# A change to a kernel

A Trainium2 kernel in raw Bass. Each change is traced through the code before it is run; then its result is given, and at the end why.

## The inputs

From the reference program:

~~~python
D_MODEL = 2048
BATCH = 1
SEQ = 512
DEPTH = 1
DEC_BATCH = 1
DEC_SEQ = 32
PAST_LEN = 256
CHUNK = 64
N_META = 16
MIX_WIDTH = D_MODEL
HEAD_DIM = 128
ATTN_WIDTH = MIX_WIDTH // 2
CONV_WIDTH = MIX_WIDTH - ATTN_WIDTH
N_HEADS = ATTN_WIDTH // HEAD_DIM
CONV_GROUP = 128
CONV_K = 3
D_FF = ((8 * D_MODEL // 3 + 255) // 256) * 256
IN_WIDTH = 3 * ATTN_WIDTH + 3 * CONV_WIDTH
SPLITS = [ATTN_WIDTH, 2 * ATTN_WIDTH, 3 * ATTN_WIDTH, 3 * ATTN_WIDTH + CONV_WIDTH, 3 * ATTN_WIDTH + 2 * CONV_WIDTH]
Q_BLOCK = 128
EPS = 1e-6
SB_SCALE = HEAD_DIM ** -0.5
kernel_name = "hymba_stickbreak_shortconv_stream_step"
_drawn_inputs = setup_inputs
def setup_inputs(seed: int = 0) -> dict:
    key = jax.random.key(seed)
    ks = jax.random.split(key, 20)
    f32 = jnp.float32
    def nrm(k, shape, scale):
        return jax.random.normal(k, shape, f32) * scale
    def gain(k, shape):
        return 1.0 + 0.05 * jax.random.normal(k, shape, f32)
    return {
        "x_prompt": nrm(ks[0], (BATCH, SEQ, D_MODEL), 1.0),
        "x_sample": nrm(ks[1], (DEC_BATCH, DEC_SEQ, D_MODEL), 1.0),
        "cache_k": nrm(ks[2], (DEPTH, DEC_BATCH, PAST_LEN, N_HEADS, HEAD_DIM), 1.0),
        "cache_v": nrm(ks[3], (DEPTH, DEC_BATCH, PAST_LEN, N_HEADS, HEAD_DIM), 1.0),
        "state_conv": nrm(ks[4], (DEPTH, DEC_BATCH, CONV_K - 1, CONV_WIDTH), 1.0),
        "meta": nrm(ks[5], (N_META, D_MODEL), 1.0),
        "w_in": nrm(ks[6], (DEPTH, D_MODEL, IN_WIDTH), D_MODEL ** -0.5),
        "w_out": nrm(ks[7], (DEPTH, MIX_WIDTH, D_MODEL), MIX_WIDTH ** -0.5),
        "conv_w": nrm(ks[8], (DEPTH, CONV_K, CONV_WIDTH), CONV_K ** -0.5),
        "g_pre_mix": gain(ks[9], (DEPTH, D_MODEL)),
        "g_post_mix": gain(ks[10], (DEPTH, D_MODEL)),
        "g_attn_out": gain(ks[11], (DEPTH, ATTN_WIDTH)),
        "g_conv_out": gain(ks[12], (DEPTH, CONV_WIDTH)),
        "g_pre_ffn": gain(ks[13], (DEPTH, D_MODEL)),
        "g_post_ffn": gain(ks[14], (DEPTH, D_MODEL)),
        "w_gate": nrm(ks[15], (DEPTH, D_MODEL, D_FF), D_MODEL ** -0.5),
        "w_up": nrm(ks[16], (DEPTH, D_MODEL, D_FF), D_MODEL ** -0.5),
        "w_down": nrm(ks[17], (DEPTH, D_FF, D_MODEL), D_FF ** -0.5),
    }
def setup_inputs(seed=0):
    import zlib
    import numpy as np
    out = dict(_drawn_inputs(seed))
    spreads = {}
    factors = {}
    for name, (base, spread) in spreads.items():
        noise = np.random.default_rng([zlib.crc32(name.encode()), seed]).standard_normal(out[name].shape)
        drawn = base * np.exp(spread * noise) if base else spread * noise
        out[name] = __import__('jax').numpy.asarray(drawn.astype(out[name].dtype))
    for name, factor in factors.items():
        out[name] = (out[name] * factor).astype(out[name].dtype)
    return out
~~~

## The kernel

This version passes the check below. Parts that the changes do not touch are left out, as marked.

~~~python
from contextlib import ExitStack
import concourse.bass as bass
from concourse import mybir
F32 = mybir.dt.float32
F32R = mybir.dt.float32r
ALU = mybir.AluOpType
ACT = mybir.ActivationFunctionType
P = 128
EPS = 1e-6
def build_layer(nc, x_prompt, x_sample, cache_k, cache_v, state_conv, meta, w_in, w_out, conv_w,
                g_pre_mix, g_post_mix, g_attn_out, g_conv_out, g_pre_ffn, g_post_ffn,
                w_gate, w_up, w_down,
                y_prompt, y_sample, new_k_prompt, new_v_prompt, new_conv_prompt,
                new_k_sample, new_v_sample, new_conv_sample, h_scratch):
    D = x_prompt.shape[2]
    SEQ = x_prompt.shape[1]
    NMETA = meta.shape[0]
    TP = NMETA + SEQ
    TS = x_sample.shape[1]
    T = TP + TS
    HALF = T // 2
    LATE = slice(NMETA, T)
    LHALF = (T - NMETA) // 2
    KC = D // P
    HEADS = cache_k.shape[3]
    GROUPS = conv_w.shape[2] // P
    PAST = cache_k.shape[2]
    DFF = w_gate.shape[2]
    TAIL = TP % P
    MAIN = TP - TAIL
    QB = MAIN // P
    SCALE = float(P) ** -0.5
    assert ((T - NMETA) % 4, QB, TAIL, TS, PAST, HEADS, GROUPS) == (0, 4, 16, 32, 2 * P, 8, 8)
    TK = 8
    LEAD = 3
    SLOTS = 4
    PAIR_T = 12
    IN_T = PAIR_T * (HEADS + GROUPS) // 2
    OUT_T = 2 * KC
    FB = 4
    NFB = DFF // P // FB
    FF_T = FB * 4 + KC // 2
# ... lines 43 to 45 left out
    T_OUT = IN_T
    T_FF = IN_T + OUT_T
# ... lines 48 to 52 left out
    BNN = BTT + TAIL
    ZW = BNN + TS
# ... lines 55 to 59 left out
    C_PREFFN, C_POSTFFN = 88, 104
    NCOL = 120
    with ExitStack() as ctx:
        def sb(name, shape, dt=F32):
            return ctx.enter_context(nc.sbuf_tensor(name, shape, dt))
        def sem(name):
            return ctx.enter_context(nc.semaphore(name))
        act_hi = sb("act_hi", [P, KC, T], F32R)
        act_lo = sb("act_lo", [P, KC, T], F32R)
        wide = sb("wide", [P, KC * T])
        wide_c = wide[:, :].rearrange("p (c t) -> p c t", c=KC)
        misc = sb("misc", [P, KC * T])
# ... lines 72 to 76 left out
        rstd = sb("rstd", [P, T])
        buf_g = sb("buf_g", [P, T])
        buf_e = sb("buf_e", [P, T])
        ff_hi = sb("ff_hi", [P, FB, T], F32R)
        ff_lo = sb("ff_lo", [P, FB, T], F32R)
        ident = sb("ident", [P, P])
        neg1_r = sb("neg1", [P, P], F32R)
        neg1 = neg1_r[:, :].bitcast(F32)
# ... lines 85 to 89 left out
        at = 0
        qT, at = carve(at, 564)
        kT, at = carve(at, 564)
        vT, at = carve(at, 564)
        vtok_f, at = carve(at, 2 * 6 * P)
        ktok_f, at = carve(at, 6 * P)
        soft, at = carve(at, ZW)
        relu, at = carve(at, ZW)
        kc_tok_f, at = carve(at, 2 * P)
        kcT, at = carve(at, 2 * P)
        vc_f, at = carve(at, 2 * P)
        uext, at = carve(at, TP + TS + 4)
        ulast_f, at = carve(at, 4 * GROUPS)
        assert at <= KC * T
        vtok = vtok_f.rearrange("p (b j d) -> p b j d", b=2, j=6)
        ktok = ktok_f.rearrange("p (j d) -> p j d", j=6)
        kc_tok = kc_tok_f.rearrange("p (j d) -> p j d", j=2)
        vc = vc_f.rearrange("p (j d) -> p j d", j=2)
        ulast = ulast_f.rearrange("p (a g) -> p a g", a=4)
# ... lines 109 to 120 stand in the diff
        acc = [ps[:, 2 * s:2 * s + 2, 0:HALF] for s in range(2)]
        acc_late = [ps[:, 2 * s:2 * s + 2, 0:LHALF] for s in range(2)]
        def x_bank(c, j):
            n = P if j < QB else TAIL + TS
            return ps[:, 2 + 2 * (c % 3) + j // 3, (j % 3) * P:(j % 3) * P + n]
        bank_a, bank_b, bank_c, bank_d = (ps[:, 4 + j, :] for j in range(4))
        score_banks = [bank_a, bank_b, bank_c]
        x_loaded = [[sem(f"x_loaded{j}_{h}") for h in range(3)] for j in range(QB + 1)]
        cols_loaded = sem("cols_loaded")
        const_ready = sem("const_ready")
        pool_step = sem("pool_step")
        cols_turned = sem("cols_turned")
        cols_ready = sem("cols_ready")
        x_turned = sem("x_turned")
        h_left = sem("h_left")
        h_right = sem("h_right")
        x_hi_ready = sem("x_hi_ready")
        x_ready = sem("x_ready")
# ... lines 139 to 145 stand in the diff
        ms_log = sem("ms_log")
        rstd_ready = sem("rstd_ready")
        w_loaded = [sem(f"w_loaded{j}") for j in range(2)]
# ... lines 149 to 173 left out
        e_ready = sem("e_ready")
        w_made = sem("w_made")
        w_ready = sem("w_ready")
# ... lines 177 to 182 stand in the diff
        n2_log = sem("n2_log")
        norm_ready = sem("norm_ready")
        mixed = sem("mixed")
# ... lines 186 to 242 left out
        def round_weights(phase, k):
            t = tile_no(phase, k)
            nc.scalar.wait_ge(w_loaded[k % 2], 16 * loads_of(phase, k))
            if not known(t) or t >= SLOTS:
                nc.scalar.wait_ge(*tile_used(phase, k - SLOTS))
            nc.scalar.copy(w_hi[:, k % SLOTS, :], raw_slot(k)).then_inc(hi_ready, 1)
        def rest_of_weights(phase, k):
            t = tile_no(phase, k)
            nc.vector.wait_ge(hi_ready, t + 1)
            nc.vector.tensor_tensor(w_lo[:, k % SLOTS, :], raw_slot(k),
                                    w_hi[:, k % SLOTS, :].bitcast(F32),
                                    ALU.subtract).then_inc(lo_ready, 1)
        def multiply(slot, nk, width, col, x_hi, x_lo, x_at, out, ks, first, last):
            half = out.shape[2]
            token = T - 2 * half
            hi = w_hi[:, slot, :].rearrange("p (k n) -> p k n", k=nk)
            lo = w_lo[:, slot, :].rearrange("p (k n) -> p k n", k=nk)
            for k in ks:
                for w, x, begins, ends in ((hi, x_hi, first and k == 0, False), (hi, x_lo, False, False),
                                           (lo, x_hi, False, last and k == nk - 1)):
                    for h in range(2):
                        mm = nc.tensor.matmul(out[:, h, :], w[:, k, col:col + width],
                                              x[:, x_at + k, token + h * half:token + (h + 1) * half],
                                              start=begins, stop=ends)
            return mm
# ... lines 268 to 273 left out
        h_scr = h_scratch
        @block.sync
        def _(sp):
            xp = x_prompt[0]
            def load_x(h):
                f = slice(x_parts[h] * P, x_parts[h + 1] * P)
                sp.dma_start(x_tok[0][0:NMETA, f], meta[:, f]).then_inc(x_loaded[0][h], 16)
                sp.dma_start(x_tok[0][NMETA:P, f], xp[0:P - NMETA, f]).then_inc(x_loaded[0][h], 16)
                for j in range(1, QB):
                    sp.dma_start(x_tok[j][:, f], xp[j * P - NMETA:(j + 1) * P - NMETA, f])\
                      .then_inc(x_loaded[j][h], 16)
                sp.dma_start(x_tok[QB][0:TAIL, f], xp[SEQ - TAIL:SEQ, f]).then_inc(x_loaded[QB][h], 16)
                sp.dma_start(x_tok[QB][TAIL:TAIL + TS, f], x_sample[0][:, f]).then_inc(x_loaded[QB][h], 16)
            def load(phase, k, src):
                t = tile_no(phase, k)
                if not known(t) or t >= 2:
                    sp.wait_ge(lo_ready, t - 1)
                dst = raw_slot(k).rearrange("p (k n) -> p k n", k=src.shape[-2])
                sp.dma_start(dst, src).then_inc(w_loaded[k % 2], 16)
            def load_pair(p, bases):
                phase = (PAIR_T, p, 0)
                q = 2 * (p if bases[0] < 3 * AW else p - HEADS // 2)
                for k in range(PAIR_T):
                    u, c, half = k // 6, k % 6 // 2, k % 2
# ... lines 298 to 302 left out
            phase0 = (PAIR_T, 0, 0)
            def load_first(k):
                u, c, half = k // 6, k % 6 // 2, k % 2
                load(phase0, k, w_in_v[:, TK * half:TK * (half + 1),
                                       HEAD_COLS[c] + u * P:HEAD_COLS[c] + (u + 1) * P])
            load_x(0)
            load_first(0)
# ... lines 310 to 321 stand in the diff
                load_pair(r + 1, HEAD_COLS)
            with sp.Fori(HEADS // 2, (HEADS + GROUPS) // 2) as p:
                load_pair(p, CONV_COLS)
            def load_out(q):
                at_col = q * 2 * P
                for k in range(4):
                    load((4, q, T_OUT), k, w_out_v[:, TK * (k % 2):TK * (k % 2 + 1),
                                                   bass.ds(at_col + k // 2 * P, P)])
            for q in range(2):
                load_out(q)
            sp.wait_ge(mixed, HEADS + GROUPS)
            sp.wait_ge(conv_stored, 32)
# ... lines 334 to 341 stand in the diff
            with sp.Fori(0, NFB) as b:
                phase = (FF_T, b, T_FF)
                for k in range(4 * FB):
                    f, src = k // 4, (w_gate_v, w_up_v)[k % 4 // 2]
                    load(phase, k, src[:, TK * (k % 2):TK * (k % 2 + 1), bass.ds(b * FB * P + f * P, P)])
                for m in range(KC // 2):
                    load(phase, 4 * FB + m, w_down_v[:, bass.ds(b, 1), :, 2 * P * m:2 * P * (m + 1)]
                         .rearrange("p b k n -> p (b k) n"))
            for c in range(KC):
                s, f = c % 4, slice(c * P, (c + 1) * P)
                sp.wait_ge(y_copied, c + 1)
                sp.dma_start(y_prompt[0][:, f].rearrange("(j p) n -> p j n", p=P), y_tok[:, s, 0:QB, :])\
                  .then_inc(y_stored[s], 16)
                sp.dma_start(y_sample[0][:, f], y_tok[0:TS, s, QB, :]).then_inc(y_stored[s], 16)
            for s in range(4):
                sp.wait_ge(y_stored[s], 32 * (KC // 4))
        @block.tensor
        def _(pe):
# ... lines 360 to 377 stand in the diff
                    points[2 * half + 1]()
# ... lines 379 to 386 stand in the diff
                        pe.wait_ge(h_left, c - 2)
                        pe.wait_ge(h_right, c - 2)
                    if c == 2:
                        pe.wait_ge(cols_ready, 1)
                    for j in range(QB + 1):
                        if c in x_parts:
                            pe.wait_ge(x_loaded[j][x_parts.index(c)], 32 if j in (0, QB) else 16)
# ... lines 394 to 399 stand in the diff
                        pe.wait_ge(lo_ready, k // TK + 1)
                    pe.wait_ge(x_ready, k + 1)
                    mm = multiply(k // TK, TK, P, 0, act_hi, act_lo, k // TK * TK, acc[0], [k % TK],
                                  k < TK, k >= TK)
                    if k % TK == TK - 1:
                        mm.then_inc((first_used, chunk_done)[k // TK], 1)
            pe.wait_ge(h_left, KC)
            pe.wait_ge(h_right, KC)
            def input_sums():
                pe.wait_ge(diag_ready, 1)
                for j in range(QB + 1):
                    n = P if j < QB else TAIL + TS
                    mm = nc.tensor.matmul((bank_a, bank_b)[j // 4][:, j % 4 * P:j % 4 * P + n], neg1[0:n, :],
                                          buf_e[0:n, j * P:j * P + n], start=j % 4 == 0, stop=True,
                                          skip_group_check=True)
                mm.then_inc(ms_ready, 1)
            def row_sums(r):
                pe.wait_ge(sq_added, (KC - 1) * r)
                for part, x in enumerate((buf_g[:, LATE], squares[(KC - 1) % 2])):
                    if part:
                        pe.wait_ge(sq_made, KC * r)
                    for h, bank in enumerate((bank_a, bank_b)):
                        mm = nc.tensor.matmul(bank[:, 0:LHALF], neg1[:, :], x[:, h * LHALF:(h + 1) * LHALF],
                                              start=part == 0, stop=part == 1)
                mm.then_inc(ms_ready, 1)
            def into(out, w, x, start=False):
                return nc.tensor.matmul(out, w, x, start=start, stop=True, skip_group_check=True)
            def scores(a):
# ... lines 428 to 444 left out
                into(bank_c[0:TS, BNN - B2:ZW - B2], kT[:, TP:T], qT[:, TP:T]).then_inc(z_ready, 1)
            def exponents(a):
# ... lines 447 to 458 left out
                for j in range(1, QB):
                    n = MAIN - j * P
                    for i in range(j):
                        end = key_block_at[i] % 512 + MAIN - i * P
# ... lines 463 to 470 left out
                spread(BC - B2, TS, 2, neg1[0:TS, :], relu[0:TS, BNN:ZW]).then_inc(e_ready, 1)
            def attend(a, par, bank_free):
# ... lines 473 to 481 left out
                for j in range(QB):
                    into(bank_c[:, 0:TAIL], v[:, j, :], soft[:, BT + j * TAIL:BT + (j + 1) * TAIL],
                         start=j == 0)
                into(bank_c[:, 0:TAIL], v[0:TAIL, QB, :], soft[0:TAIL, BTT:BNN])
                for j in range(2):
# ... lines 487 to 495 stand in the diff
                    bank = bank_d
                into(bank[:, 256:256 + T - MAIN], neg1[:, :], buf_e[:, MAIN:T], start=True)\
                    .then_inc(n2_ready, 1)
            def turn_cache(i, *bank_free):
                pe.wait_ge(kc_loaded, 16 * (i + 1))
                pe.wait_ge(*bank_free)
                for j in range(2):
                    mm = turn(bank_d[:, j * P:(j + 1) * P], kc_tok[:, j, :], P)
                mm.then_inc(kc_turned, 1)
            def turn_main(src, done, copied, bank_free):
                pe.wait_ge(*copied)
                pe.wait_ge(*bank_free)
                for j in range(QB):
                    mm = turn(bank_d[:, j * P:(j + 1) * P], src[:, j * P:(j + 1) * P], P)
                mm.then_inc(done, 1)
            def turn_ends(i):
                pe.wait_ge(k_copied, i + 1)
                for j, src in enumerate((vT, kT)):
# ... lines 514 to 523 stand in the diff
                    if has_attention:
                        scores(a)
                    if has_norm:
                        norm_main(n, ends_copied, i)
                def after_half_of_k():
                    if not has_attention:
# ... lines 530 to 532 left out
                at_point = {
# ... lines 534 to 536 left out
                    11: lambda: turn_main(kT, k_turned, (chunk_copied, 3 * i + 2),
                                          (o_copied, i) if has_attention else (v_copied, i + 1)),
                }
                if has_norm:
                    at_point[4] = lambda: norm_ends(n)
                if has_attention:
                    at_point[1] = lambda: turn_ends(a)
# ... lines 544 to 552 stand in the diff
                    def after_first_tile():
                        scores(last)
                        norm_main(last - 1, ends_copied, HEADS)
                    at_point = {1: lambda: turn_ends(last), 2: after_first_tile,
                                4: lambda: norm_ends(last - 1), 7: lambda: exponents(last),
                                9: lambda: attend(last, last % 2, (n2_log, last))}
                else:
                    at_point = {6: lambda: norm_main(i - 1, n2_log, i - 1), 8: lambda: norm_ends(i - 1)}
# ... lines 561 to 567 stand in the diff
                for u in range(2):
                    head(p, u, 2 * p + u, True, True)
            for u in range(2):
                group(HEADS // 2, u, HEADS + u, first_pair=True)
            with pe.Fori(HEADS // 2 + 1, (HEADS + GROUPS) // 2) as p:
# ... lines 573 to 575 left out
            def last_norm_and_rows():
                norm_main(HEADS + GROUPS - 1, n2_log, HEADS + GROUPS - 1)
                norm_ends(HEADS + GROUPS - 1, bank_c)
                pe.wait_ge(u_ends, GROUPS)
                turn(bank_a[0:4 * GROUPS, 0:P], ulast_f, P).then_inc(ulast_turned, 1)
            def mix_chunk(c):
                return mix_split[c // TK], c % TK + 1
            def two_chunks(tile0, x_wait, lag, between):
                for c in range(KC + lag):
                    for j, k in ((0, c), (1, c - lag)):
                        if not 0 <= k < KC:
                            continue
                        if k % TK == 0:
                            pe.wait_ge(lo_ready, tile0 + 2 * j + k // TK + 1)
                        if j == 0:
                            pe.wait_ge(*x_wait(c))
                        mm = multiply(2 * j + k // TK, TK, P, 0, act_hi, act_lo, k // TK * TK, acc_late[j],
                                      [k % TK], k < TK, k >= TK)
                        if k % TK == TK - 1:
                            mm.then_inc((first_used, chunk_done)[k // TK], 1)
# ... lines 596 to 602 stand in the diff
            row_sums(1)
            def ffn_block(b, first):
                phase = (FF_T, b, T_FF)
# ... lines 606 to 612 left out
                for m in range(KC // 2):
                    k = 4 * FB + m
                    pe.wait_ge(lo_ready, tile_no(phase, k) + 1)
                    for ks in ((range(FB - 1), range(FB - 1, FB)) if m == 0 else (range(FB),)):
                        for o in range(2):
                            no = ch + 2 * FB + 2 * m + o
                            if ks[0] == 0:
                                pe.wait_ge(chunk_copied, no - 1)
                            for kk in ks:
                                if m == 0 and o == 0:
                                    pe.wait_ge(ff_ready, b * FB + kk + 1)
                                mm = multiply(k % SLOTS, FB, P, o * P, *hidden, 0, acc_late[o], [kk],
                                              True, True)
                            if ks[-1] == FB - 1:
                                mm.then_inc(chunk_done, 1)
# ... lines 628 to 631 left out
            for c in range(KC):
# ... lines 633 to 636 left out
                for j in range(QB + 1):
                    n = P if j < QB else TS
                    at_t = NMETA + j * P
                    mm = turn(ps[0:n, 2 * s + j // 3, (j % 3) * P:(j % 3 + 1) * P],
                              resid[:, c, at_t:at_t + n], P)
                mm.then_inc(y_turned, 1)
        @block.scalar
        def _(act):
            A = nc.scalar.activation
# ... lines 646 to 661 left out
            def make_rstd(r):
# ... lines 663 to 666 left out
                if r:
                    A(out.rearrange("p (h t) -> p h t", h=2), ps[:, 4:6, 0:LHALF], ACT.Ln,
                      scale=-1.0 / D, bias=eps[:, 0:1]).then_inc(ms_log, 1)
# ... lines 670 to 674 left out
                A(out, out, ACT.Exp, scale=-0.5).then_inc(rstd_ready, 1)
            def norm_log_main(n):
                act.wait_ge(n1_ready, n + 1)
                A(buf_e[:, 0:MAIN], bank_d[:, 0:MAIN], ACT.Ln, scale=-1.0 / P, bias=eps[:, 0:1])\
                    .then_inc(n1_log, 1)
            def norm_finish(n, bank=bank_d):
# ... lines 681 to 684 left out
                A(buf_e[:, :], buf_e[:, :], ACT.Exp, scale=-0.5).then_inc(norm_ready, 1)
# ... lines 686 to 693 left out
            def soft_finish(a):
                act.wait_ge(abs_ready, a + 1)
                A(soft, soft, ACT.Exp, scale=-1.0).then_inc(exp_ready, 1)
                act.wait_ge(exp_ready, a + 1)
                A(soft, soft, ACT.Ln, bias=1.0).then_inc(log_ready, 1)
            def softplus_high(a):
                act.wait_ge(sp_ready, a + 1)
                A(sp_hi, relu, ACT.Copy).then_inc(sp_hi_ready, 1)
            def weights_of(a):
                act.wait_ge(e_ready, a + 1)
                for bank, at_z, n in parts:
                    last = A(soft[:, at_z:at_z + n], bank[:, 0:n], ACT.Exp)
                last.then_inc(w_made, 1)
            def square_mix(src, n, ready):
                act.wait_ge(*ready)
# ... lines 709 to 714 stand in the diff
                out = squares[par]
                if len(src.shape) == 3:
                    out = out.rearrange("p (h t) -> p h t", h=2)
                A(out, src, ACT.Square).then_inc(sq_made, 1)
            for at_col, rows in ((C_STATE, state_conv[0, 0]), (C_CONVW, conv_w[0]),
# ... lines 720 to 723 left out
                act.dma_start(col_rows[at_col:at_col + rows.shape[0], :], rows).then_inc(cols_loaded, 16)
            def square_x(h, j):
                n = P if j < QB else TAIL + TS
                k = (QB + 1) * h + j
                for part in ((0, 1), (2,))[h]:
                    act.wait_ge(x_loaded[j][part], 32 if j in (0, QB) else 16)
                if k >= 2:
                    act.wait_ge(x_squared, k - 1)
                A(squares_out[0:n, k % 2, :],
                  x_tok[j][0:n, h * D // 2:(h + 1) * D // 2], ACT.Square,
                  accum_out=sq_sums[0:n, h, j:j + 1]).then_inc(x_squared, 1)
            act.wait_ge(const_ready, 4)
# ... lines 736 to 750 stand in the diff
                    act.wait_ge(cols_ready, 1)
                act.wait_ge(h_left, c + 1)
                act.wait_ge(h_right, c + 1)
                A(act_hi[:, c, :], h_ring[:, s, :], ACT.Copy, scale=cols[:, C_PREMIX + c:C_PREMIX + c + 1])\
# ... lines 755 to 761 left out
            def head(p, u, i, has_attention, has_norm):
                a, n = i - 1, i - 2
                for s in range(6):
                    if s == 1 and has_attention:
                        soft_finish(a)
                        if has_norm:
                            norm_finish(n)
                    round_weights((PAIR_T, p, 0), 6 * u + s + LEAD)
# ... lines 770 to 775 stand in the diff
                        if has_attention:
                            soft_begin(a)
                    if s == 1:
                        if not has_attention:
                            make_rstd(0)
                        if has_attention:
# ... lines 782 to 792 left out
            def group(p, u, i, first_pair=False):
                last = HEADS - 1
                for s in range(6):
# ... lines 796 to 799 left out
                    if first_pair and u == 0:
# ... lines 801 to 803 left out
                        if s == 1:
                            softplus_high(last)
                            act.wait_ge(ends_copied, HEADS)
# ... lines 807 to 833 left out
            end = HEADS + GROUPS
            def mix_high(c):
                act.wait_ge((first_used, chunk_done)[c // TK], 3 * end)
                act.wait_ge(mixed, c + 1)
                nc.scalar.copy(act_hi[:, c, LATE], wide_c[:, c, LATE]).then_inc(mix_hi, 1)
# ... lines 839 to 854 left out
            act.dma_start(new_conv_sample[0, 0].rearrange("a (g p) -> (a g) p", p=P),
                          rows[2 * GROUPS:4 * GROUPS, :]).then_inc(conv_stored, 16)
# ... lines 857 to 864 left out
            act.wait_ge(mixed, end)
# ... lines 866 to 870 left out
            for c in range(KC):
                act.wait_ge(*h2_made(c))
                A(act_hi[:, c, LATE], resid[:, c, LATE], ACT.Copy,
                  scale=cols[:, c + C_PREFFN:c + C_PREFFN + 1]).then_inc(f_hi, 1)
# ... lines 875 to 878 left out
            def ffn_block(b, first, last):
                phase = (FF_T, b, T_FF)
                ch = b * FF_CH + CH_FF
                for k in range(FF_T):
# ... lines 883 to 885 left out
                    if f < FB and k % 4 == 1:
# ... lines 887 to 890 left out
                        A(buf_e[:, LATE], buf_g[:, LATE], ACT.Exp, scale=-1.0).then_inc(e_neg, 1)
                    if f < FB and k % 4 == 3:
                        act.wait_ge(chunk_copied, ch + 2 * f + 2)
                        nc.scalar.copy(ff_hi[:, f, LATE], buf_g[:, LATE]).then_inc(ff_hi_ready, 1)
# ... lines 895 to 913 left out
        def _(dve):
            V = nc.vector
            def column(at_col):
                return cols[:, bass.ds(at_col, 1)] if not known(at_col) else cols[:, at_col:at_col + 1]
            def in_halves(x):
# ... lines 919 to 935 stand in the diff
                V.tensor_copy(ktok[0:TAIL, QB, :], bank_d[0:TAIL, P:2 * P])
                V.tensor_copy(vtok[0:TS, par, QB + 1, :], bank_d[0:TS, 2 * P:3 * P])
                V.tensor_copy(ktok[0:TS, QB + 1, :], bank_d[0:TS, 3 * P:4 * P]).then_inc(ends_copied, 1)
# ... lines 939 to 941 left out
            def softplus_rest(a):
                dve.wait_ge(sp_hi_ready, a + 1)
                V.tensor_tensor(sp_lo, relu, sp_hi.bitcast(F32), ALU.subtract).then_inc(sp_split, 1)
            def outputs(a):
                dve.wait_ge(o_ready, a + 1)
                V.tensor_copy(buf_g[:, 0:MAIN], bank_d[:, 0:MAIN])
                V.tensor_copy(buf_g[:, MAIN:T], bank_c[:, 0:T - MAIN]).then_inc(o_copied, 1)
            def conv(g):
                dve.wait_ge(u_ends, g + 1)
                taps = [column(g + C_CONVW + GROUPS * j) for j in range(3)]
                for j in range(3):
                    if j:
                        dve.wait_ge(conv_step, 4 * g + j)
                    for to, n, at_u in ((0, TP, 0), (TP, TS, TP + 2)):
# ... lines 956 to 958 left out
                        else:
                            last = V.scalar_tensor_tensor(out=vT[:, to:to + n], in0=x, scalar=taps[j],
# ... lines 961 to 963 left out
                V.tensor_tensor(vT[:, 0:T], vT[:, 0:T], qT[:, 0:T], ALU.mult).then_inc(conv_step, 1)
            def conv_input(no, par, g):
                dve.wait_ge(chunk_done, no + 1)
# ... lines 967 to 969 left out
                V.tensor_tensor(uext[:, 4 + TP:4 + T], acc[par][:, 1, TP - HALF:HALF], kT[:, TP:T],
                                ALU.mult).then_inc(chunk_copied, 1)
                state = cols[:, C_STATE:C_STATE + 2 * GROUPS].rearrange("p (a g) -> p a g", a=2)
                V.tensor_copy(uext[:, 2 + TP:4 + TP].unsqueeze(2), state[:, :, bass.ds(g, 1)])
                dve.wait_ge(chunk_copied, no + 1)
                V.tensor_copy(ulast[:, 0:2, bass.ds(g, 1)], uext[:, TP:2 + TP].unsqueeze(2))
                V.tensor_copy(ulast[:, 2:4, bass.ds(g, 1)], uext[:, 2 + T:4 + T].unsqueeze(2))\
# ... lines 977 to 994 stand in the diff
                V.scalar_tensor_tensor(out=act_lo[:, c, :], in0=h_ring[:, s, :], scalar=column(C_PREMIX + c),
                                       in1=act_hi[:, c, :].bitcast(F32), op0=ALU.mult,
                                       op1=ALU.subtract).then_inc(x_ready, 1)
                if c in (6, 12):
                    rest_of_weights((PAIR_T, 0, 0), c // 6)
# ... lines 1000 to 1008 stand in the diff
                    .then_inc(x_summed, 1)
                dve.wait_ge(x_summed, 1)
                for j in range(QB + 1):
                    n = P if j < QB else TAIL + TS
                    ins = V.tensor_scalar(buf_e[0:n, j * P:j * P + n], ident[0:n, 0:n],
                                          sq_sums[0:n, 0, j:j + 1], None, ALU.mult)
                ins.then_inc(diag_ready, 1)
            def head(p, u, i, has_attention, has_norm):
                a, n = i - 1, i - 2
                no = 3 * i
                for s in range(6):
                    if s == 1:
                        if has_attention:
# ... lines 1022 to 1027 stand in the diff
                    rest_of_weights((PAIR_T, p, 0), 6 * u + s + LEAD)
                    if s == 0 and not has_attention:
                        diagonals()
                    if s == 0 and has_attention:
# ... lines 1032 to 1037 left out
                    if s == 2:
# ... lines 1039 to 1041 left out
                        V.tensor_copy(vtok[:, u, 0:QB, :], bank_d.rearrange("p (j d) -> p j d", d=P))\
                            .then_inc(v_copied, 1)
                    if s == 3:
                        copy_chunk(no + 1, (3 * u + 1) % 2, kT)
# ... lines 1046 to 1051 stand in the diff
                            dve.wait_ge(k_stored, 48 * i)
                        V.tensor_copy(ktok[:, 0:QB, :], bank_d.rearrange("p (j d) -> p j d", d=P))\
                            .then_inc(k_copied, 1)
            def group(p, u, i, first_pair=False):
                last, g, no = HEADS - 1, i - HEADS, 3 * i
                begins = first_pair and u == 0
                for s in range(6):
# ... lines 1059 to 1066 left out
                    if s == 1:
                        if not begins:
                            dve.wait_ge(conv_step, 4 * g)
                        copy_chunk(no, (3 * u) % 2, qT)
                        if begins:
                            softplus_rest(last)
# ... lines 1073 to 1078 stand in the diff
                        V.tensor_tensor(kT[:, 0:T], kT[:, 0:T], rstd[:, :], ALU.mult).then_inc(c_scaled, 1)
                    if s == 4:
                        if begins:
                            outputs(last)
# ... lines 1083 to 1088 stand in the diff
            with dve.Fori(1, HEADS // 2) as p:
                for u in range(2):
                    head(p, u, 2 * p + u, True, True)
            for u in range(2):
                group(HEADS // 2, u, HEADS + u, first_pair=True)
            with dve.Fori(HEADS // 2 + 1, (HEADS + GROUPS) // 2) as p:
                for u in range(2):
                    group(p, u, 2 * p + u)
            def mix_rest(c):
                dve.wait_ge(mix_hi, c + 1)
                V.tensor_tensor(act_lo[:, c, LATE], wide_c[:, c, LATE], act_hi[:, c, LATE].bitcast(F32),
                                ALU.subtract).then_inc(mix_split[1], 1)
            conv(GROUPS - 1)
# ... lines 1102 to 1107 stand in the diff
            dve.wait_ge(ulast_turned, 1)
            V.tensor_copy(relu[0:4 * GROUPS, 0:P], bank_a[0:4 * GROUPS, 0:P]).then_inc(ulast_copied, 1)
            def out_round(q, k_from):
                for k in range(4):
                    if k >= k_from:
                        rest_of_weights((4, q, T_OUT), k + LEAD)
                    if k % 2:
# ... lines 1115 to 1117 left out
                        V.tensor_scalar(in_halves(out), acc_late[k // 2], column(c + C_POSTMIX), None,
                                        ALU.mult).then_inc(chunk_copied, 1)
# ... lines 1120 to 1128 left out
            for c in range(-2, KC):
# ... lines 1130 to 1134 left out
                if c >= 0:
                    dve.wait_ge(f_hi, c + 1)
                    V.scalar_tensor_tensor(out=act_lo[:, c, LATE], in0=resid[:, c, LATE],
                                           scalar=column(c + C_PREFFN), in1=act_hi[:, c, LATE].bitcast(F32),
                                           op0=ALU.mult, op1=ALU.subtract).then_inc(f_split, 1)
# ... lines 1140 to 1142 left out
            def ffn_block(b, first, last):
                phase = (FF_T, b, T_FF)
                ch = b * FF_CH + CH_FF
                for k in range(FF_T):
# ... lines 1147 to 1149 left out
                    if f < FB:
                        if k % 4 == 1:
# ... lines 1152 to 1160 left out
                            else:
                                dve.wait_ge(ff_ready, b * FB + f)
                                V.tensor_tensor(in_halves(gate), acc_late[0], in_halves(one_over_rms),
                                                ALU.mult).then_inc(chunk_copied, 1)
                        step = b * 4 * FB + 4 * f
                        if k % 4 == 2:
# ... lines 1167 to 1171 left out
                            V.tensor_tensor(gate, gate, sigmoid, ALU.mult).then_inc(ff_step, 1)
                            dve.wait_ge(ff_step, step + 3)
                            V.tensor_tensor(gate, gate, one_over_rms, ALU.mult).then_inc(ff_step, 1)
                        if k % 4 == 3:
# ... lines 1176 to 1180 left out
                            V.tensor_tensor(ff_lo[:, f, LATE], gate, ff_hi[:, f, LATE].bitcast(F32),
                                            ALU.subtract).then_inc(ff_ready, 1)
                    else:
                        for o in range(2):
# ... lines 1185 to 1187 left out
                            ins = V.tensor_copy(y, acc_late[o]) if first else V.tensor_tensor(y, acc_late[o], y, ALU.add)
                            ins.then_inc(chunk_copied, 1)
# ... lines 1190 to 1194 left out
            for c in range(-1, KC):
                if c + 1 < KC:
                    V.scalar_tensor_tensor(out=wide_c[:, c + 1, LATE], in0=wide_c[:, c + 1, LATE],
                                           scalar=column(c + 1 + C_POSTFFN), in1=one_over_rms,
                                           op0=ALU.mult, op1=ALU.mult).then_inc(y_scaled, 1)
                if c >= 0 and y_adder(c) == 0:
                    add_to_stream(c, y_scaled, y_ready)
        def add_square(pool, r, c):
            total, square = buf_g[:, LATE], squares[c % 2]
            pool.wait_ge(sq_made, KC * (r - 1) + c + 1)
            if c == 0:
                ins = nc.gpsimd.tensor_copy(total, square)
            else:
                pool.wait_ge(sq_added, (KC - 1) * (r - 1) + c)
                ins = nc.gpsimd.tensor_tensor(total, total, square, ALU.add)
            ins.then_inc(sq_added, 1)
        @block.gpsimd
        def _(pool):
            G = nc.gpsimd
            G.memset(neg1, -1.0).then_inc(const_ready, 1)
# ... lines 1215 to 1221 left out
            def mask(buf, made, ready, heads):
                pool.wait_ge(x_squared, 2 * (QB + 1))
# ... lines 1224 to 1279 left out
~~~

## The check

Each version is built for the chip and then run in the instruction-level simulator with its race detector on. The run must end, and the outputs must be finite and agree with the reference within bounds. A version can fail by a data race, a semaphore race, a deadlock, NaN or inf, wrong values, a read of memory that it has not written, or a refusal by the build. The simulator fills memory that was never written with NaN and refuses most reads of bytes that still belong to an earlier tile.

## Change 1, to the kernel above

~~~diff
--- before.py
+++ after.py
@@ -109,12 +109,15 @@
         sp_hi, sp_lo = (ff[:, :, :].rearrange("p f t -> p (f t)")[:, 0:ZW] for ff in (ff_hi, ff_lo))
         tri_r = ff_hi[:, :, :].rearrange("p f t -> p (f t)")[:, ZW:ZW + P]
         tri = tri_r.bitcast(F32)
+        sq_hi = ff_hi[:, :, :].rearrange("p f t -> p (f t)")[:, ZW + P:ZW + P + MAIN]
+        sq_lo = ff_lo[:, :, :].rearrange("p f t -> p (f t)")[:, ZW:ZW + MAIN]
         x_tok = [wide[:, j * D:(j + 1) * D] for j in range(QB)] + [misc[:, 0:D]]
-        h_ring = misc[:, D:D + 4 * T].rearrange("p (s t) -> p s t", s=4)
-        col_rows = misc[0:NCOL, D + 4 * T:D + 4 * T + P]
-        end = D + 4 * T + P
+        RING = 8
+        end = D + RING * T
+        h_ring = misc[:, D:end].rearrange("p (s t) -> p s t", s=RING)
+        col_rows = wide[0:NCOL, QB * D:QB * D + P]
         squares_out = misc[:, end:end + D].rearrange("p (s n) -> p s n", s=2)
-        assert end + D <= at
+        assert end + D <= KC * T
         squares = [buf_e[:, LATE], w_raw[:, RAW:RAW + T - NMETA]]
         y_tok = w_raw[:, 0:4 * (QB + 1) * P].rearrange("p (s j f) -> p s j f", s=4, j=5)
         ps = ctx.enter_context(nc.psum_tensor("ps", [P, 8, 512], F32))
@@ -139,7 +142,7 @@
         x_squared = sem("x_squared")
         x_summed = sem("x_summed")
         diag_ready = sem("diag_ready")
-        h_stored = [sem(f"h_stored{j}") for j in range(4)]
+        h_stored = [sem(f"h_stored{j}") for j in range(RING)]
         sq_made = sem("sq_made")
         sq_added = sem("sq_added")
         ms_ready = sem("ms_ready")
@@ -177,6 +180,8 @@
         o_ready = sem("o_ready")
         o_copied = sem("o_copied")
         sq_ready = sem("sq_ready")
+        sq_hi_ready = sem("sq_hi_ready")
+        sq_split = sem("sq_split")
         n1_ready = sem("n1_ready")
         n1_log = sem("n1_log")
         n2_ready = sem("n2_ready")
@@ -310,12 +315,14 @@
             load_x(1)
             load_x(2)
             load_first(1)
+            for j in range(QB + 1):
+                sp.wait_ge(x_loaded[j][2], 32 if j in (0, QB) else 16)
             for c in range(KC):
                 if c in (8, 12):
                     load_first(c // 4)
                 sp.wait_ge(h_left, c + 1)
                 sp.wait_ge(h_right, c + 1)
-                sp.dma_start(h_scr[:, c, :], h_ring[:, c % 4, :]).then_inc(h_stored[c % 4], 16)
+                sp.dma_start(h_scr[:, c, :], h_ring[:, c % RING, :]).then_inc(h_stored[c % RING], 16)
             for k in range(4, PAIR_T):
                 load_first(k)
             with sp.Fori(0, HEADS // 2 - 1) as r:
@@ -334,8 +341,8 @@
             sp.wait_ge(k_stored, 48 * HEADS)
             for j in range(2):
                 sp.wait_ge(v_stored[j], 48 * HEADS // 2)
-            for j in range(4):
-                sp.wait_ge(h_stored[j], 16 * (KC // 4))
+            for j in range(RING):
+                sp.wait_ge(h_stored[j], 16 * (KC // RING))
             sp.dma_start(resid, h_scr).then_inc(h_loaded, 16)
             with sp.Fori(2, KC // 2) as q:
                 load_out(q)
@@ -360,18 +367,15 @@
             acts = (act_hi, act_lo)
             hidden = (ff_hi, ff_lo)
             halves_of_tile = (list(range(TK // 2)), list(range(TK // 2, TK)))
-            def chunk(phase, k, no, points, x_wait=None):
+            def chunk(phase, k, no, points, late=False):
                 if not known(no) or no >= 2:
                     pe.wait_ge(chunk_copied, no - 1)
-                out = (acc if phase[0] == PAIR_T else acc_late)[(k // 2) % 2]
+                out = (acc_late if late or phase[0] != PAIR_T else acc)[(k // 2) % 2]
                 for half in range(2):
                     pe.wait_ge(lo_ready, tile_no(phase, k + half) + 1)
                     for part in range(2):
-                        for kk in halves_of_tile[part]:
-                            if x_wait is not None:
-                                pe.wait_ge(*x_wait(TK * half + kk))
-                            mm = multiply((k + half) % SLOTS, TK, P, 0, *acts, TK * half, out, [kk],
-                                          half == 0, half == 1)
+                        mm = multiply((k + half) % SLOTS, TK, P, 0, *acts, TK * half, out,
+                                      halves_of_tile[part], half == 0, half == 1)
                         if part == 0:
                             points[2 * half]()
                     mm.then_inc((first_used, chunk_done)[half], 1)
@@ -379,8 +383,6 @@
             def turn(out, src, n):
                 return nc.tensor.transpose(out, src, ident[0:n, 0:n])
             pe.wait_ge(const_ready, 4)
-            pe.wait_ge(cols_loaded, 16 * 8)
-            turn(bank_d[:, 0:NCOL], col_rows, NCOL).then_inc(cols_turned, 1)
             for c in range(KC + 3):
                 if c < KC:
                     if c >= 3:
@@ -394,6 +396,9 @@
                         n = P if j < QB else TAIL + TS
                         mm = turn(x_bank(c, j), x_tok[j][0:n, c * P:(c + 1) * P], n)
                     mm.then_inc(x_turned, 1)
+                if c == 1:
+                    pe.wait_ge(cols_loaded, 16 * 8)
+                    turn(bank_d[:, 0:NCOL], col_rows, NCOL).then_inc(cols_turned, 1)
                 if c >= 3:
                     k = c - 3
                     if k % TK == 0:
@@ -487,9 +492,10 @@
                     into(bank_c[:, TAIL:TAIL + TS], vc[:, j, :], soft[:, BC + j * TS:BC + (j + 1) * TS])
                 into(bank_c[:, TAIL:TAIL + TS], v[0:TS, QB + 1, :], soft[0:TS, BNN:ZW]).then_inc(o_ready, 1)
             def norm_main(n, *bank_free):
-                pe.wait_ge(sq_ready, n + 1)
+                pe.wait_ge(sq_split, n + 1)
                 pe.wait_ge(*bank_free)
-                into(bank_d[:, 0:MAIN], neg1[:, :], buf_e[:, 0:MAIN], start=True).then_inc(n1_ready, 1)
+                into(bank_d[:, 0:MAIN], neg1_r[:, :], sq_hi, start=True)
+                into(bank_d[:, 0:MAIN], neg1_r[:, :], sq_lo).then_inc(n1_ready, 1)
             def norm_ends(n, bank=None):
                 if bank is None:
                     pe.wait_ge(n1_log, n + 1)
@@ -514,10 +520,10 @@
                     turn(bank_d[0:TAIL, j * P:(j + 1) * P], src[:, MAIN:TP], P)
                     mm = turn(bank_d[0:TS, (2 + j) * P:(3 + j) * P], src[:, TP:T], P)
                 mm.then_inc(ends_turned, 1)
-            def walk(p, u, i, at_point, begin=0):
+            def walk(p, u, i, at_point, late, begin=0):
                 for c in range(begin, 3):
                     points = [at_point.get(4 * c + m, lambda: None) for m in range(1, 5)]
-                    chunk((PAIR_T, p, 0), 6 * u + 2 * c, 3 * i + c, points)
+                    chunk((PAIR_T, p, 0), 6 * u + 2 * c, 3 * i + c, points, c == late)
             def head(p, u, i, has_attention, has_norm):
                 a, n = i - 1, i - 2
                 def after_first_tile():
@@ -544,9 +550,9 @@
                     at_point[7] = lambda: exponents(a)
                     at_point[9] = lambda: attend(a, (u + 1) % 2, (v_copied, i + 1))
                 if not known(i) or i > 0:
-                    walk(p, u, i, at_point)
+                    walk(p, u, i, at_point, 2)
                 else:
-                    walk(p, u, i, at_point, begin=1)
+                    walk(p, u, i, at_point, 2, begin=1)
             def group(p, u, i, first_pair=False):
                 last = HEADS - 1
                 if first_pair and u == 0:
@@ -561,7 +567,7 @@
                     if first_pair:
                         at_point[2] = lambda: norm_main(last, o_copied, HEADS)
                         at_point[4] = lambda: norm_ends(last)
-                walk(p, u, i, at_point)
+                walk(p, u, i, at_point, 0)
             for u in range(2):
                 head(0, u, u, u > 0, False)
             with pe.Fori(1, HEADS // 2) as p:
@@ -596,7 +602,7 @@
                     if c in between:
                         between[c]()
             pe.wait_ge(chunk_copied, CH_OUT)
-            two_chunks(T_OUT, mix_chunk, 2, {4: last_norm_and_rows})
+            two_chunks(T_OUT, mix_chunk, 2, {6: last_norm_and_rows})
             with pe.Fori(1, KC // 2) as q:
                 for c in range(2):
                     chunk((4, q, T_OUT), 2 * c, 2 * q + CH_OUT + c, no_points)
@@ -709,6 +715,8 @@
                 if not known(n) or n > 0:
                     act.wait_ge(mixed, n)
                 A(buf_e[:, :], src, ACT.Square).then_inc(sq_ready, 1)
+                act.wait_ge(sq_ready, n + 1)
+                A(sq_hi, buf_e[:, 0:MAIN], ACT.Copy).then_inc(sq_hi_ready, 1)
             def square_row(src, r, c, par):
                 if not known(c) or c > 1:
                     act.wait_ge(sq_added, (KC - 1) * (r - 1) + c - 1)
@@ -736,15 +744,15 @@
             A(rstd[:, 0:1], eps[:, 0:1], ACT.Copy)
             def copy_right(c):
                 act.wait_ge(x_turned, c + 1)
-                if c >= 4:
-                    act.wait_ge(h_stored[c % 4], 16 * (c // 4))
-                    act.wait_ge(x_ready, c - 3)
-                A(h_ring[:, c % 4, 3 * P:T], ps[:, 3 + 2 * (c % 3), 0:T - 3 * P], ACT.Copy)\
+                if c >= RING:
+                    act.wait_ge(h_stored[c % RING], 16 * (c // RING))
+                    act.wait_ge(x_ready, c - RING + 1)
+                A(h_ring[:, c % RING, 3 * P:T], ps[:, 3 + 2 * (c % 3), 0:T - 3 * P], ACT.Copy)\
                     .then_inc(h_right, 1)
             copy_right(0)
             round_weights((PAIR_T, 0, 0), 0)
             for c in range(KC):
-                s = c % 4
+                s = c % RING
                 if c + 1 < KC:
                     copy_right(c + 1)
                 if c == 0:
@@ -770,6 +778,10 @@
                     if s == 0:
                         if has_attention:
                             act.wait_ge(kc_turned, i)
+                        else:
+                            act.wait_ge(x_squared, 2 * (QB + 1))
+                            for j in range(RING):
+                                act.wait_ge(h_stored[j], 16 * (KC // RING))
                         load_cache(kc_v, i, kc_tok, kc_loaded)
                         if has_norm:
                             norm_log_main(n)
@@ -919,17 +931,22 @@
                 return x.rearrange("p (h t) -> p h t", h=2)
             def copy_chunk(no, par, out, scale=None):
                 dve.wait_ge(chunk_done, no + 1)
-                if scale is None:
+                if out is qT:
+                    ins = V.scalar_tensor_tensor(out=in_halves(out[:, LATE]), in0=acc_late[par],
+                                                 scalar=1.0 if scale is None else scale,
+                                                 in1=in_halves(rstd[:, LATE]), op0=ALU.mult, op1=ALU.mult)
+                else:
                     ins = V.tensor_tensor(in_halves(out[:, 0:T]), acc[par], in_halves(rstd[:, :]), ALU.mult)
-                else:
-                    ins = V.scalar_tensor_tensor(out=in_halves(out[:, 0:T]), in0=acc[par], scalar=scale,
-                                                 in1=in_halves(rstd[:, :]), op0=ALU.mult, op1=ALU.mult)
                 ins.then_inc(chunk_copied, 1)
             def mix(n, src, at_col):
                 dve.wait_ge(norm_ready, n + 1)
                 out = wide_c[:, bass.ds(n, 1), :].rearrange("p c t -> p (c t)")
                 V.scalar_tensor_tensor(out=out, in0=src, scalar=column(at_col), in1=buf_e[:, :],
                                        op0=ALU.mult, op1=ALU.mult).then_inc(mixed, 1)
+            def rest_of_squares(n):
+                dve.wait_ge(sq_hi_ready, n + 1)
+                V.tensor_tensor(sq_lo, buf_e[:, 0:MAIN], sq_hi.bitcast(F32), ALU.subtract)\
+                    .then_inc(sq_split, 1)
             def ends(a, par):
                 dve.wait_ge(ends_turned, a + 1)
                 V.tensor_copy(vtok[0:TAIL, par, QB, :], bank_d[0:TAIL, 0:P])
@@ -977,18 +994,18 @@
                     .then_inc(u_ends, 1)
             V.memset(eps[:, :], EPS)
             V.memset(sq_sums[:, :, :], 0.0).then_inc(const_ready, 1)
+            def copy_left(c):
+                dve.wait_ge(x_turned, c + 1)
+                if c >= RING:
+                    dve.wait_ge(h_stored[c % RING], 16 * (c // RING))
+                V.tensor_copy(h_ring[:, c % RING, 0:3 * P], ps[:, 2 + 2 * (c % 3), 0:3 * P]).then_inc(h_left, 1)
+            copy_left(0)
             dve.wait_ge(cols_turned, 1)
             V.tensor_copy(cols[:, :], bank_d[:, 0:NCOL]).then_inc(cols_ready, 1)
-            def copy_left(c):
-                dve.wait_ge(x_turned, c + 1)
-                if c >= 4:
-                    dve.wait_ge(h_stored[c % 4], 16 * (c // 4))
-                V.tensor_copy(h_ring[:, c % 4, 0:3 * P], ps[:, 2 + 2 * (c % 3), 0:3 * P]).then_inc(h_left, 1)
-            copy_left(0)
             rest_of_weights((PAIR_T, 0, 0), 0)
             dve.wait_ge(cols_ready, 1)
             for c in range(KC):
-                s = c % 4
+                s = c % RING
                 if c + 1 < KC:
                     copy_left(c + 1)
                 dve.wait_ge(x_hi_ready, c + 1)
@@ -1000,9 +1017,8 @@
             dve.wait_ge(h_right, KC)
             dve.wait_ge(h_left, KC)
             V.memset(bank_c[:, BTT - B2:ZW - B2], 0.0).then_inc(bank_c_clear, 1)
-            for j in range(4):
-                dve.wait_ge(h_stored[j], 16 * (KC // 4))
-            V.memset(uext[:, 0:2], 0.0)
+            for j in range(RING):
+                dve.wait_ge(h_stored[j], 16 * (KC // RING))
             def diagonals():
                 dve.wait_ge(x_squared, 2 * (QB + 1))
                 V.tensor_tensor(sq_sums[:, 0, :], sq_sums[:, 0, :], sq_sums[:, 1, :], ALU.add)\
@@ -1022,6 +1038,8 @@
                             softplus(a)
                         else:
                             dve.wait_ge(rstd_ready, 1)
+                            V.memset(qT[:, 0:NMETA], 0.0)
+                            V.memset(uext[:, 0:2], 0.0)
                         dve.wait_ge(kc_turned, i + 1)
                         V.tensor_copy(kcT, bank_d[:, 0:2 * P]).then_inc(kc_copied, 1)
                         copy_chunk(no, (3 * u) % 2, vT)
@@ -1046,6 +1064,8 @@
                     if s == 4 and has_attention:
                         outputs(a)
                     if s == 5:
+                        if has_attention:
+                            rest_of_squares(a)
                         copy_chunk(no + 2, (3 * u + 2) % 2, qT, SCALE)
                         dve.wait_ge(k_turned, i + 1)
                         if has_attention:
@@ -1073,6 +1093,8 @@
                             mix(last - 1, buf_g[:, :], C_ATTN + last - 1)
                         elif first_pair:
                             mix(last, buf_g[:, :], C_ATTN + last)
+                    if s == 2 and not begins:
+                        rest_of_squares(i - 1)
                     if s == 3:
                         copy_chunk(no + 1, (3 * u + 1) % 2, kT)
                         dve.wait_ge(chunk_copied, no + 2)
@@ -1083,6 +1105,8 @@
                         else:
                             mix(i - 1, vT[:, 0:T], g - 1 + C_CONV)
                     if s == 5:
+                        if begins:
+                            rest_of_squares(last)
                         conv_input(no + 2, (3 * u + 2) % 2, g)
             for u in range(2):
                 head(0, u, u, u > 0, False)
@@ -1102,6 +1126,8 @@
             rest_of_weights((4, 0, T_OUT), LEAD)
             for c in range(TK, KC - 1):
                 mix_rest(c)
+                if c == 9:
+                    rest_of_squares(HEADS + GROUPS - 1)
             rest_of_weights((4, 0, T_OUT), LEAD + 1)
             mix(HEADS + GROUPS - 1, vT[:, 0:T], C_CONV + GROUPS - 1)
             mix_rest(KC - 1)
~~~

### Trace

1. Hunks in order.
- Aliases: new `sq_hi`, `sq_lo` in the tails of `ff_hi`, `ff_lo`; ring of 8 in `misc`; `col_rows` moves to `wide`; `squares_out` moves up; the assert changes.
- Semaphores: 8 `h_stored`, plus `sq_hi_ready`, `sq_split`.
- SP: waits on `x_loaded[j][2]`, ring modulus, final `h_stored` count.
- PE: `chunk` loses `x_wait` and gains `late`; cols turn moves to c == 1; `norm_main` becomes two F32R matmuls; `walk` takes `late` (2 in heads, 0 in groups); `between` key goes from 4 to 6.
- ACT: `sq_hi` copy, ring guards, head-0 waits before `load_cache`.
- DVE: `copy_chunk` writes only LATE for `qT`; `rest_of_squares` in four places; `copy_left(0)` before the cols copy; `uext` memset moved, `qT` memset added.

2. Sizes. T = 560, TP = 528, MAIN = 512, KC*T = 8960. `end` = 2048 + 8*560 = 6528; `squares_out` is 6528..8576, inside 8960. `col_rows` is `wide` 8192..8320, after the four `x_tok` blocks. The causal blocks (1280), 4*TAIL, 2*TS, TAIL and TS suggest ZW = 1456; the layout lines are left out. Then `sq_hi` ends at 1456+128+512 = 2096 and `sq_lo` at 1968, both below FB*T = 2240. `tri` occupies ZW..ZW+128 of `ff_hi` and `sp_hi`, `sp_lo` end at ZW, so none overlap.

3. Who now shares bytes in `misc`? With that ZW, soft is 3996..5452, relu 5452..6908, `kc_tok` 6908, `kcT` 7164, `vc` 7420, `uext` 7676..8240, `ulast` 8240..8272. The ring 2048..6528 covers vtok, ktok, soft and most of relu; `squares_out` covers the rest of relu through `ulast`.
DVE waits every `h_stored[j]` at 32 before the heads. ACT now waits `x_squared` at 10 and every `h_stored` before the first `load_cache`, so the DMA into `kc_tok` cannot meet a square being written. `kcT` is copied after `rstd_ready`, and `diagonals()` has waited `x_squared` before that. The `uext` memset is moved behind the same waits, as its new overlap needs. The pool's mask waits `x_squared`; its body is left out, and printed soft and relu uses belong to heads with attention.

4. Ring by hand. c = 0..7 waits for nothing. At c = 8 `copy_left` and `copy_right` wait `h_stored[0] >= 16`, and ACT waits `x_ready >= 1`, DVE's last read of slot 0. At c = 15 these are slot 7, 16, and `x_ready >= 8`. Can DVE overwrite what ACT still reads? DVE waited `x_hi_ready` for c-8 in its own earlier trip. Each slot gets two stores, the second issued only after the first was counted: 16*(16//8) = 32. One in-flight DMA per semaphore, as the Trainium skill's DMA page wants.

5. Startup deadlock? SP's new wait is for loads already issued: 32 for j = 0 and 4, 16 otherwise, matching the increments. `load_first(2)` at c = 8 needs `lo_ready >= 1`; `load_first(3)` at c = 12 needs 2, given by DVE's trip 6. PE turns x chunk 0, then chunk 1 into banks 4 and 5, then the cols into bank 7. Trip c = 2 uses banks 6 and 7 and waits `cols_ready`. DVE does `copy_left(0)` on `x_turned >= 1`, then waits `cols_turned`; ACT's `copy_right(1)` needs `x_turned >= 2`, issued before the cols turn. No cycle.

6. Moved `col_rows`: the ACT DMAs fill those rows before `cols_loaded`, and PE waits 16*8. `wide_c` is written only by `mix`, well after the turn. Closed by the `cols_ready` chain.

7. Late q. LHALF = 272; `multiply` gets half = 272, token = 560-544 = 16, which is LATE. PE parity (3u+c)%2 matches DVE's `par`. In a head c = 2 is q; in a group c = 0 is the chunk copied into `qT`; k, v and `conv_input` keep the full width. Out, in0 and in1 are all [P,2,272], with only in0 in PSUM, so the Vector operand rule holds.
Are `qT` columns 0..15 ever unwritten? The memset stands in head 0, s == 1, after `rstd_ready`; the earlier x turns out of `x_tok[4]`'s bytes were observed through `x_turned`, and ACT's squares through `x_squared`. The later signalled DVE copies precede PE's `scores`. Printed later writers of `qT` use LATE only, so the zeros persist. Zero queries and zero conv gates affect only meta outputs, and `mix_high`, `mix_rest` take LATE; keys and values of meta tokens remain whole. Values agree.

8. Squares: read and write order. ACT: square, `sq_ready`, wait, `sq_hi` copy, `sq_hi_ready`. DVE: `sq_lo`, `sq_split`. PE waits `sq_split >= n+1`, then one matmul with start and one accumulating into bank_d, 512 columns, F32R on both sides. `neg1_r` is the declared F32R tensor holding exactly -1.0.
Reuse: ACT's square n waits `mixed >= n`, which follows `norm_ready`, `n1_log` and `n1_ready` of n-1, so PE and DVE have finished with `sq_hi`, `sq_lo`. `norm_log_main` overwrites `buf_e` only after `n1_ready`, hence after DVE's subtraction. `norm_ends` reads `buf_e` tail after `norm_main` on the same engine.

9. New DVE waits: can they block? Head s == 5: `outputs(a)` ran at s == 4, and ACT's square needs `o_copied` and `mixed`, not the q copy. Tile 6u+8 on ACT needs tile 6u+4 used, incremented after half 0 of chunk 2, following attend at point 9. That closes. Group 0 handles square 7 at s == 5, before group 1's point 2. In group 1, `mix(7)` at s == 1 releases square 8, then s == 2 splits it, and PE wants it at point 6, which follows the `first_used` increment of chunk 1. ACT's square placement is left out, but previously PE blocked at this same point on `sq_ready`, so it cannot lie behind tile uses later than that.

10. Tail. PE now runs `last_norm_and_rows` after trip c = 6, needing `mix_split[0] >= 7`; DVE splits squares after `mix_rest(9)`, whose printed predecessors need tile 3 and `mix_hi` up to 10. PE is not yet at c = 7, so tile 0's `first_used` is unavailable; DVE's `LEAD+1` weights come after `rest_of_squares`. Would ACT wait `n1_ready` before `mix_high(9)`? That would close a cycle, but lines 839 to 854 are left out, so this is a residual risk and not a finding. The ulast turn uses bank 4, outside the accumulators in banks 0 to 3.

11. `x_wait` as a keyword: no printed call passes it to `chunk`; `two_chunks` has its own parameter. Lines 606 to 612 are left out.

12. Weighing. No fault follows from the printed lines. The riskiest new accesses are the cache DMA and `uext` under the moved `squares_out`, closed by `act.wait_ge(x_squared, 2 * (QB + 1))` and the memset behind `rstd_ready`. The next risk is DVE's late split at c == 9 against the hidden ACT order, a possible deadlock. The forecast is a pass.

Verdict before the run: it passes the check (chance of passing: 79 in 100).

### Result

The version passed the check.

## Why change 1 passed

A near version failed with a data race:

~~~text
RaceCondition: Single-core race (core 0)
WRITE(misc) without proper synchronization with prior op WRITE(misc) which is Activation instruction #52, but this WRITE is only synchronized with Activation instructions through #51.
Prior Instruction I-6917 : ACT Activation wait:S[x_squared]>=6 out=[dt.float32@misc_set+7552:[[8960, 128], [1, 1024]], dt.float32@sq_sums_set+7:[[10, 128], [1, 1]]] in=[dt.float32@wide_set+5120:[[8960, 128], [1, 1024]], 0, 1, 0] func=ActivationFunctionType.Square  update:S[x_squared]++1
Current Instruction I-8175 : DVE Memset wait:S[h_stored7]>=32 out=[dt.float32@misc_set+7676:[[8960, 128], [1, 2]]] mode=Const constant=0 
~~~

From that version to this one:

~~~diff
--- before.py
+++ after.py
@@ -1020,5 +1020,4 @@
             for j in range(RING):
                 dve.wait_ge(h_stored[j], 16 * (KC // RING))
-            V.memset(uext[:, 0:2], 0.0)
             def diagonals():
                 dve.wait_ge(x_squared, 2 * (QB + 1))
@@ -1041,4 +1040,5 @@
                             dve.wait_ge(rstd_ready, 1)
                             V.memset(qT[:, 0:NMETA], 0.0)
+                            V.memset(uext[:, 0:2], 0.0)
                         dve.wait_ge(kc_turned, i + 1)
                         V.tensor_copy(kcT, bank_d[:, 0:2 * P]).then_inc(kc_copied, 1)
~~~

The larger ring pushes `squares_out` up to `misc` 6528..8576, over `uext`, which starts at 7676. The place most easily broken is the first two columns of `uext`: ACT's `Square` writes there while DVE clears them.

The near version kept `V.memset(uext[:, 0:2], 0.0)` right after DVE's `h_stored` waits. Those waits cover ring stores and follow only some ACT work, not the last squares. The message names the pair: ACT #52 writes `misc` from 7552 for 1024 elements, DVE's Memset writes 7676 and 7677, and DVE was synchronized with ACT only through #51.

This version issues the memset after `dve.wait_ge(rstd_ready, 1)`. Before that, `diagonals()` at s == 0 holds DVE on `dve.wait_ge(x_squared, 2 * (QB + 1))`, all 10 squares. Either wait orders the write. The cache DMA into `kc_tok` has its own guard, `act.wait_ge(x_squared, 2 * (QB + 1))`, before `load_cache`.

The rule comes from the message, and from the skill's overview: engines run in parallel and are ordered only by semaphores, so a write over another engine's bytes needs a wait on that engine's completion.

On a chip. No chip run of this version is shown, and a pass in the simulator leaves that open.

The trace in hindsight. The forecast was right. Step 3 decided it: it found the overlap and the `x_squared` wait ahead of the moved memset. Its `uext` at 7676, and the second half of step 2's `squares_out`, which begins at 6528 + 1024 = 7552, agree with the message. Step 6 is false in one clause: `wide_c` is not written only by `mix`, since the printed loop that increments `y_scaled` has `out=wide_c[:, c + 1, LATE]`; that write too comes long after the columns are turned. Step 3 is loose in two: the ring covers `vtok` (1692..3228) only from 2048 on, and a printed use of `relu`, the DVE copy that increments `ulast_copied`, stands in the tail and not in a head with attention. None of these changes the verdict. Steps 2 and 3 rest on ZW = 1456, inferred because the layout lines are left out; the printed 7676 equals 4764 + 2*ZW, which confirms 1456. Step 10 left open a cycle through the hidden ACT order in the tail, and step 9 inferred ACT's place for the squares; the pass settles both for the simulator. Step 11's unseen `x_wait` callers caused no build failure.

To carry over. When a scratch buffer grows or moves over aliased bytes, list every early initialiser and DMA into those bytes and check that each is ordered after the last writes and reads of the scratch, not only after a neighbouring buffer's.
